# A change to a kernel

A Trainium2 kernel in raw Bass. Each change is traced through the code before it is run; then its result is given, and at the end why.

## The inputs

From the reference program:

~~~python
D_MODEL = 1024
BATCH = 1
SEQ = 512
DEPTH = 1
HEAD_DIM = 64
SB_HEADS = 8
DIL_GROUPS = ((128, 1), (512, 4), (2048, 16))
DIL_KV_HEADS = 4
DIL_Q_HEADS = DIL_KV_HEADS * len(DIL_GROUPS)
D_FF = 2816
ROPE_THETA = 10000.0
RMS_EPS = 1e-6
Q_BLOCK = 128
SB_W = SB_HEADS * HEAD_DIM
DQ_W = DIL_Q_HEADS * HEAD_DIM
DKV_W = DIL_KV_HEADS * HEAD_DIM
IN_SIZES = (SB_W, SB_W, SB_W, DQ_W, DKV_W, DKV_W, 2 * D_MODEL)
IN_WIDTH = SB_W * 3 + DQ_W + 2 * DKV_W + 2 * D_MODEL
kernel_name = "hybrid_stickbreak_dilated_macaron"
_drawn_inputs = setup_inputs
def setup_inputs(seed: int = 0) -> dict:
    key = jax.random.key(seed)
    ks = jax.random.split(key, 20)
    def w(k, shape, fan_in):
        return jax.random.normal(k, shape, jnp.float32) * fan_in ** -0.5
    def gain(k, shape):
        return 1.0 + 0.05 * jax.random.normal(k, shape, jnp.float32)
    L = DEPTH
    return {
        "x": jax.random.normal(ks[0], (BATCH, SEQ, D_MODEL), jnp.float32),
        "g_ffn1": gain(ks[1], (L, D_MODEL)),
        "w1_a": w(ks[2], (L, D_MODEL, D_FF), D_MODEL),
        "w3_a": w(ks[3], (L, D_MODEL, D_FF), D_MODEL),
        "w2_a": w(ks[4], (L, D_FF, D_MODEL), D_FF),
        "g_mix": gain(ks[5], (L, D_MODEL)),
        "w_in": w(ks[6], (L, D_MODEL, IN_WIDTH), D_MODEL),
        "b_gate": 0.01 * jax.random.normal(ks[7], (L, 2 * D_MODEL), jnp.float32),
        "w_sb_out": w(ks[8], (L, SB_W, D_MODEL), SB_W),
        "w_dil_out": w(ks[9], (L, DKV_W, D_MODEL), DKV_W),
        "w_o": w(ks[10], (L, D_MODEL, D_MODEL), D_MODEL),
        "g_ffn2": gain(ks[11], (L, D_MODEL)),
        "w1_b": w(ks[12], (L, D_MODEL, D_FF), D_MODEL),
        "w3_b": w(ks[13], (L, D_MODEL, D_FF), D_MODEL),
        "w2_b": w(ks[14], (L, D_FF, D_MODEL), D_FF),
        "g_final": gain(ks[15], (D_MODEL,)),
    }
def setup_inputs(seed=0):
    import zlib
    import numpy as np
    out = dict(_drawn_inputs(seed))
    spreads = {}
    factors = {'b_gate': 31.981, 'g_ffn2': 3.006}
    for name, (base, spread) in spreads.items():
        noise = np.random.default_rng([zlib.crc32(name.encode()), seed]).standard_normal(out[name].shape)
        drawn = base * np.exp(spread * noise) if base else spread * noise
        out[name] = __import__('jax').numpy.asarray(drawn.astype(out[name].dtype))
    for name, factor in factors.items():
        out[name] = (out[name] * factor).astype(out[name].dtype)
    return out
~~~

## The kernel

This version passes the check below. Parts that the changes do not touch are left out, as marked.

~~~python
from contextlib import ExitStack
import numpy as np
import concourse.bass as bass
from concourse import mybir
P = 128
SEQ = 512
D = 1024
KD = D // P
FF = 2816
NF = FF // P
CHUNKS = ((0, 8), (8, 8), (16, 6))
HD = 64
SB_PAIRS = 4
DL_PAIRS = 2
NG = 3
DIL = 4
BLK = SEQ // P
EPS = 1e-6
NEG = -1e30
RING = 4
FFN_UNITS = 3 * NF + 2
FFN_A = 0
MIX = 2 * NF + len(CHUNKS) * KD
MIX_UNITS = 3 * SB_PAIRS + (NG + 2) * DL_PAIRS
GATE = MIX + MIX_UNITS
END = GATE + KD
WO = END + 3 * KD
FFN_B = WO + KD
UNITS = FFN_B + 2 * NF + len(CHUNKS) * KD
DL_FILL = (2, 1, 2, 1, 2, 1, 2, 2, 1, 2, 1, 2, 1, 2, 1, 2)
START_STEPS = ([("x", 0)] + [("w", (u, 0)) for u in range(RING)] + [("x", k) for k in range(1, KD // 2)]
# ... lines 32 to 34 left out
END_COLS = ((0, 1024), (1024, 512), (1536, 256))
SB_BANKS = (((1, 0), (3, 384)), ((2, 0),), ((0, 0),))
SB_WIDTH = (512, 256, 512)
SB_AT = (0, 512, 768)
def chunk_base(base, c):
    return base + sum(2 * n + KD for _, n in CHUNKS[:c])
def unit_width(u):
    for base in (FFN_A, FFN_B):
        for c, (_, n) in enumerate(CHUNKS):
            at = chunk_base(base, c) + 2 * n
            if at <= u < at + KD:
                return n * P
    if END <= u < WO:
        return END_COLS[(u - END) % 3][1]
    return KD * P
def sb_block(i):
    for b, parts in enumerate(SB_BANKS):
        for blk, col in parts:
            if blk == i:
                return b, col
def mix_schedule():
# ... lines 56 to 58 left out
    def fill(n):
        for _ in range(n):
            half, u = halves.pop(0)
            s.append((half, u))
            if half == "Ua" and MIX < u <= GATE:
                s.append(("fin", u - 1))
            if half == "Ub" and u >= GATE:
                held.append(u)
        if ("dpv", 1) in s:
            while held:
                s.append(("gate", held.pop(0)))
# ... lines 70 to 83 left out
    for n, (j, r) in enumerate(blocks):
# ... lines 85 to 90 left out
        fill(1)
        if r == 0 and j:
            s.append(("dpv", j - 1))
        s.append(("dturn", (j, r)))
        s.append(("dlo", (j, r)))
        if r == 0 and j:
            s.append(("dy", j - 1))
    s.append(("dpv", 2 * DL_PAIRS - 1))
# ... lines 99 to 101 left out
MIX_STEPS = mix_schedule()
FINS = [w for kind, w in MIX_STEPS if kind == "fin"]
def mix_kind(u):
    n = u - MIX
    if n < 3 * SB_PAIRS:
        return ("q", "k", "v")[n % 3], n // 3, 0
    n -= 3 * SB_PAIRS
    g = n % (NG + 2)
    return ("rq" if g < NG else ("rk", "rv")[g - NG]), n // (NG + 2), min(g, NG - 1)
ROPES = [u for u in FINS if mix_kind(u)[0] in ("rq", "rk")]
TURNED = [u for u in FINS if mix_kind(u)[0] not in ("q", "k")]
def build(nc, A, out):
    F32, F32R, BF16 = mybir.dt.float32, mybir.dt.float32r, mybir.dt.bfloat16
    ALU, ACT, AX = mybir.AluOpType, mybir.ActivationFunctionType, mybir.AxisListType
    ctx = ExitStack()
    with ctx:
        def sb(name, shape, dt=F32, where=ctx):
            return where.enter_context(nc.sbuf_tensor(name, shape, dt))
        def sem(name):
            return ctx.enter_context(nc.semaphore(name))
# ... lines 122 to 176 left out
                def dl_buffers(jp, where):
                    dq_hi[jp] = sb(f"dq_hi{jp}", [P, NG, SEQ], F32R, where)
                    dq_lo[jp] = sb(f"dq_lo{jp}", [P, NG, SEQ], F32R, where)
                    dk_hi[jp] = sb(f"dk_hi{jp}", [P, SEQ], F32R, where)
                    dk_lo[jp] = sb(f"dk_lo{jp}", [P, SEQ], F32R, where)
                    dv_hi[jp] = sb(f"dv_hi{jp}", [P, DIL, P], F32R, where)
                    dv_lo[jp] = sb(f"dv_lo{jp}", [P, DIL, P], F32R, where)
# ... lines 184 to 198 left out
        acc = [ctx.enter_context(nc.psum_tensor(f"acc{i}", [P, SEQ], F32)) for i in range(RING)]
        pair_bank = ctx.enter_context(nc.psum_tensor("pair_bank", [P, 2 * SEQ], F32))
        bank = [pair_bank[:, 0:SEQ], pair_bank[:, SEQ:2 * SEQ]]
        bank += [ctx.enter_context(nc.psum_tensor(f"bank{i}", [P, SEQ], F32))[:] for i in (2, 3)]
# ... lines 203 to 209 left out
        wlo_done = sem("wlo_done")
        unit_done = sem("unit_done")
# ... lines 212 to 247 left out
        p_done = sem("p_done")
        p_step = sem("p_step")
        pt_turned = sem("pt_turned")
        pt_hi_done = sem("pt_hi_done")
        pt_split = sem("pt_split")
        dpv_done = sem("dpv_done")
        yd_hi_done = sem("yd_hi_done")
        yd_done = sem("yd_done")
        gate_done = sem("gate_done")
        merge_step = sem("merge_step")
        mg_hi_done = sem("mg_hi_done")
        mg_lo_done = sem("mg_lo_done")
        y_ready = sem("y_ready")
        out_stored = sem("out_stored")
        N_CONST = 10
        def half_cols(half):
            return slice(half * KD * P // 2, (half + 1) * KD * P // 2)
        def reads(u0, i):
            n = len([u for u in range(u0 % RING, u0, RING) if not MIX <= u < GATE])
            return n + i
        block = ctx.enter_context(nc.Block())
        @block.sync
        def _(sp):
            def load(u0, i, src):
                s = u0 % RING
                if u0 >= RING:
                    sp.wait_ge(wlo_done, 4 * i + (u0 - RING + 1))
                sp.dma_start(w_raw[:, s, 0:src.shape[-1]], src).then_inc(w_loaded[s], 16)
            def ffn(base, w13, w2, first):
                for c, (f0, n) in enumerate(CHUNKS):
                    u = chunk_base(base, c)
                    i0 = 0
                    if first and c == 0:
                        i0 = 1
                    if i0 == 1:
                        u += RING
                    with sp.Fori(0, n // 2 - i0) as i:
                        for j in range(4):
                            load(u + j, i, w13[4 * i + (2 * f0 + 4 * i0 + j)])
                    u += 4 * (n // 2 - i0)
                    for m in range(KD):
                        load(u + m, 0, w2[m, :, f0 * P:(f0 + n) * P])
            sp.dma_start(gains[:], A["gains"]).then_inc(gains_loaded, 16)
            for kind, w in START_STEPS:
                if kind == "x":
                    sp.dma_start(x[:, w, :], A["xT"][:, w, :]).then_inc(x_loaded[w], 16)
                elif kind == "w":
                    sp.dma_start(w_raw[:, w[0], half_cols(w[1])],
                                 A["w13a"][w[0], :, half_cols(w[1])]).then_inc((w_loaded if w[1] else half_loaded)[w[0]], 16)
            for t, name in ((bias, "bias"), (cos, "cos"), (sin, "sin"), (rot, "rot"), (identf, "identf"),
                            (trif, "trif"), (identb, "identb"), (mask_sb, "mask_sb"), (mask_g0, "mask_g0"),
                            (mask_g12, "mask_g12")):
                dst = t if name == "trif" else t[:]
                if name[0:4] == "mask" or name == "identb":
                    dst = dst.bitcast(mybir.dt.uint16)
                sp.dma_start(dst, A[name]).then_inc(const_loaded, 16)
            ffn(FFN_A, A["w13a"], A["w2a"], True)
            with sp.Fori(0, (MIX_UNITS - 2) // 4) as i:
                for j in range(4):
                    load(MIX + j, i, A["wmix"][4 * i + j])
            for u in range(GATE - 2, GATE):
                load(u, 0, A["wmix"][u - MIX])
            with sp.Fori(0, KD // 4) as i:
                for j in range(4):
                    load(GATE + j, i, A["wgate"][4 * i + j])
            with sp.Fori(0, KD // 4) as i:
                for j in range(12):
                    c, n = END_COLS[j % 3]
                    load(END + j, 3 * i, A["wend"][4 * i + j // 3, :, c:c + n])
            with sp.Fori(0, KD // 4) as i:
                for j in range(4):
                    load(WO + j, i, A["wo"][4 * i + j])
            ffn(FFN_B, A["w13b"], A["w2b"], False)
            for m in range(KD):
                sp.wait_ge(y_ready, m + 1)
                sp.dma_start(out[:, m, :], x[:, m, :]).then_inc(out_stored, 16)
            sp.wait_ge(out_stored, 16 * KD)
        @block.scalar
        def _(act):
            def split_hi(u0, i, width):
                s = u0 % RING
                act.wait_ge(w_loaded[s], 16 * i + 16 * (u0 // RING + 1))
                act.wait_ge(unit_done, 4 * i + (u0 - RING + 1))
                act.activation(w_hi[:, s, 0:width], w_raw[:, s, 0:width], ACT.Copy).then_inc(whi_done, 1)
            def square(m, n):
                if m >= 3:
                    act.wait_ge(sum_done, (KD - 1) * n + m - 2)
                dst = sq[:, m % 2, :] if m else ssum[:]
                act.activation(dst, x[:, m, :], ACT.Square).then_inc(sq_done, 1)
            def rms(n):
                act.wait_ge(mean_done, n + 1)
                act.activation(mean[:], mean[:], ACT.Sqrt).then_inc(rms_done, 1)
            def up_pair(base, fbase, c, i, tail, n_norm=None):
                for j in (0, 1):
                    u = base + 2 * j
                    for v in (u + 2, u + 3):
                        if n_norm != 0 or v >= RING:
                            split_hi(v, i, unit_width(v) if tail else KD * P)
                    if n_norm is not None and j == 0:
                        rms(n_norm)
                        act.preload_act_table_set("silu_and_others")
                    act.wait_ge(acc_read[u % RING], reads(u, i) + 1)
                    act.activation(act_gate[:, j, :], gate[:, j, :], ACT.Silu).then_inc(silu_done, 1)
                    act.wait_ge(prod_done, 2 * i + (fbase + j + 1))
                    act.activation(hid_hi[:, 2 * i + (j + c), :], prod[:, j, :], ACT.Copy).then_inc(hid_hi_done, 1)
            def ffn(base, fb, n_norm, n_next):
                for c, (f0, n) in enumerate(CHUNKS):
                    u = chunk_base(base, c)
                    lastpair = 1 if c == len(CHUNKS) - 1 else 0
                    lo = 1 if c == 0 else 0
                    if lo:
                        up_pair(u, fb + f0, 0, 0, True, n_norm)
                    with act.Fori(lo, n // 2 - lastpair) as i:
                        up_pair(u, fb + f0, 0, i, False)
                    if lastpair:
                        i = n // 2 - 1
                        up_pair(u + 4 * i, fb + f0 + 2 * i, 2 * i, 0, True)
                    u += 2 * n
                    for m in range(KD):
                        if u + m + 2 < UNITS:
                            split_hi(u + m + 2, 0, unit_width(u + m + 2))
                        if c == len(CHUNKS) - 1:
                            if m == 0:
                                act.preload_act_table_set("sqrt_and_others")
                            act.wait_ge(acc_read[(u + m) % RING], reads(u + m, 0) + 1)
                            square(m, n_next)
            act.preload_act_table_set("sqrt_and_others")
            act.wait_ge(gains_loaded, 16)
            for kind, w in START_STEPS:
                if kind == "x":
                    act.wait_ge(x_loaded[w], 16)
                    act.activation(xg_hi[:, w, :], x[:, w, :], ACT.Copy,
                                   scale=gains[:, 0, w:w + 1]).then_inc(xg_hi_done, 1)
                elif kind == "sq":
                    square(w, 0)
                else:
                    (u, half) = w
                    act.wait_ge((w_loaded if half else half_loaded)[u], 16)
                    act.activation(w_hi[:, u, half_cols(half)], w_raw[:, u, half_cols(half)],
                                   ACT.Copy).then_inc(whi_done if half else half_hi_done, 1)
            ffn(FFN_A, 0, 0, 1)
            for kind, w in MIX_STEPS:
                if kind == "Ua":
                    split_hi(w + 2, 0, unit_width(w + 2))
                elif kind == "norm":
                    rms(w)
                    act.preload_act_table_set("natural_log_exp_and_others")
                elif kind == "gate":
                    act.wait_ge(acc_read[w % RING], reads(w, 0) + 1)
                    act.wait_ge(hbias_made, 1)
                    act.activation(gsb[:, w - GATE, :], gsb[:, w - GATE, :], ACT.Tanh, scale=0.5,
                                   bias=hbias[:, 0, w - GATE:w - GATE + 1]).then_inc(gate_done, 1)
                elif kind == "fin":
                    what, pair, g = mix_kind(w)
                    n = w - MIX
                    if what in "qk":
                        act.wait_ge(raw_done, n + 1)
                        dst = (sq_hi if what == "q" else sk_hi)[:, pair % 2, :]
                        src = raw[:, w % 2, :]
                    elif what in ("rq", "rk"):
                        act.wait_ge(rope_step, 3 * (ROPES.index(w) + 1))
                        dst = dq_hi[pair][:, g, :] if what == "rq" else dk_hi[pair][:]
                        src = roped[:]
                    else:
                        act.wait_ge(turned, TURNED.index(w) + 1)
                        if what == "v":
                            dst = sv_hi[:, pair % 2, :, :]
                            src = acc[w % RING][:].rearrange("p (b c) -> p b c", b=BLK)
                        else:
                            dst = dv_hi[pair][:]
                            src = acc[w % RING][:].rearrange("p (b c) -> p b c", b=DIL)
                    if what == "q" or what == "k":
                        if pair >= 2 and what == "q":
                            act.wait_ge(z_done, 3 * (2 * pair - 2))
                    if what == "v" and pair >= 2:
                        act.wait_ge(pv_done, 2 * pair - 2)
                    if what == "rq" and g == 0 and pair == 1:
                        act.wait_ge(pv_done, 2 * SB_PAIRS)
                    act.activation(dst, src, ACT.Copy).then_inc(op_hi_done, 1)
                elif kind == "scores":
                    for b in range(3):
                        t = 3 * w + b
                        e = ebuf[:, SB_AT[b]:SB_AT[b] + SB_WIDTH[b]]
                        act.wait_ge(z_done, t + 1)
                        if w:
                            act.wait_ge(a_split, 3 * (w - 1) + b + 1)
                        act.activation(e, bank[b][:, 0:SB_WIDTH[b]], ACT.Abs).then_inc(soft_step, 1)
                        act.wait_ge(soft_step, 3 * t + 1)
                        act.activation(e, e, ACT.Exp, scale=-1.0).then_inc(soft_step, 1)
                        act.wait_ge(soft_step, 3 * t + 2)
                        act.activation(e, e, ACT.Ln, bias=1.0).then_inc(soft_step, 1)
                elif kind == "suffix":
                    if w == 2 * SB_PAIRS - 1:
                        act.preload_act_table_set("exp_and_others")
                    for b in range(3):
                        act.wait_ge(suffix_done, 3 * w + b + 1)
                        act.activation(ebuf[:, SB_AT[b]:SB_AT[b] + SB_WIDTH[b]], bank[b][:, 0:SB_WIDTH[b]],
                                       ACT.Exp).then_inc(a_done, 1)
                elif kind == "y":
                    rows = slice(HD * (w % 2), HD * (w % 2) + HD)
                    act.wait_ge(pv_done, w + 1)
                    act.activation(ys_hi[rows, w // 2, :], bank[3][rows, :], ACT.Copy).then_inc(ys_hi_done, 1)
                elif kind == "dscores":
                    n = DIL * w[0] + w[1]
                    act.wait_ge(max_step, 2 * (n + 1))
                    if n >= 2:
                        act.wait_ge(pt_turned, n - 1)
                    if n == 0:
                        act.wait_ge(pv_done, 2 * SB_PAIRS)
                    act.activation(prob[:, n % 2, :], pair_bank[:, 0:6 * P], ACT.Exp,
                                   bias=stats[:, n % 2, 1:2], scale=HD ** -0.5,
                                   accum_out=stats[:, n % 2, 2:3]).then_inc(p_done, 1)
                elif kind == "dturn":
                    j, r = w
                    n = DIL * j + r
                    act.wait_ge(pt_turned, n + 1)
                    if r == 0 and j:
                        act.wait_ge(dpv_done, j)
                    act.activation(pT_hi[:, :, r * P:(r + 1) * P], bank[2].rearrange("p (b c) -> p b c", b=DIL),
                                   ACT.Copy).then_inc(pt_hi_done, 1)
                elif kind == "dy":
                    rows = slice(HD * (w % 2), HD * (w % 2) + HD)
                    act.wait_ge(dpv_done, w + 1)
                    act.activation(yd_hi[rows, w // 2, :].rearrange("c (p r) -> c r p", r=DIL),
                                   bank[3][rows, :].rearrange("c (r p) -> c r p", r=DIL),
                                   ACT.Copy).then_inc(yd_hi_done, 1)
            for i in range(KD // 4):
                for j in range(12):
                    v = END + 12 * i + j + 2
                    split_hi(v, 0, unit_width(v))
                    m = 4 * i + j // 3
                    if j % 3 == 0:
                        act.wait_ge(acc_read[(END + j) % RING], reads(END + j, 3 * i) + 1)
                        act.activation(gdl[:, j // 3 % 2, :], gdl[:, j // 3 % 2, :], ACT.Tanh, scale=0.5,
                                       bias=hbias[:, 1, m:m + 1]).then_inc(gate_done, 1)
                    if j % 3 == 2:
                        act.wait_ge(merge_step, m + 1)
                        act.activation(mg_hi[:, m, :], part[:, 0, :], ACT.Copy, scale=0.5).then_inc(mg_hi_done, 1)
            for m in range(KD):
                split_hi(WO + m + 2, 0, KD * P)
                if m == 0:
                    act.preload_act_table_set("sqrt_and_others")
                act.wait_ge(acc_read[(WO + m) % RING], reads(WO + m, 0) + 1)
                square(m, 2)
            ffn(FFN_B, NF, 2, 3)
            act.wait_ge(mean_done, 4)
            act.activation(col[:], col[:], ACT.Sqrt).then_inc(rms_done, 1)
        @block.vector
        def _(dve):
            def split_lo(u0, i, width):
                s = u0 % RING
                dve.wait_ge(whi_done, 4 * i + (u0 + 1))
                dve.wait_ge(unit_done, 4 * i + (u0 - RING + 1))
                dve.tensor_tensor(w_lo[:, s, 0:width], w_raw[:, s, 0:width], w_hi[:, s, 0:width].bitcast(F32),
                                  ALU.subtract).then_inc(wlo_done, 1)
            def prep(m, n):
                g = gains[:, n, m:m + 1]
                if n:
                    dve.tensor_scalar(xg_hi[:, m, :], x[:, m, :], g, None, ALU.mult).then_inc(xg_hi_done, 1)
                dve.wait_ge(xg_hi_done, KD * n + m + 1)
                dve.scalar_tensor_tensor(xg_lo[:, m, :], x[:, m, :], g, xg_hi[:, m, :].bitcast(F32),
                                         ALU.mult, ALU.subtract).then_inc(xg_lo_done, 1)
            def add_square(m, n):
                if m:
                    dve.wait_ge(sq_done, KD * n + m + 1)
                    if m > 1:
                        dve.wait_ge(sum_done, (KD - 1) * n + m - 1)
                    dve.tensor_tensor(ssum[:], ssum[:], sq[:, m % 2, :], ALU.add).then_inc(sum_done, 1)
            def norm(n):
                dve.wait_ge(sumsq_done, n + 1)
                dve.tensor_scalar(mean[:], bank[0], 1.0 / D, EPS, ALU.mult, ALU.add).then_inc(mean_done, 1)
                dve.wait_ge(rms_done, n + 1)
                dve.reciprocal(rstd[:], mean[:]).then_inc(rstd_done, 1)
                dve.wait_ge(rstd_done, n + 1)
            def up_pair(base, fbase, c, i, tail, n_norm=None):
                for j in (0, 1):
                    u = base + 2 * j
                    for v in (u + 2, u + 3):
                        if n_norm != 0 or v >= RING:
                            split_lo(v, i, unit_width(v) if tail else KD * P)
                    if n_norm is not None and j == 0:
                        norm(n_norm)
                    for t, dst in ((0, gate), (1, up)):
                        s = (u + t) % RING
                        dve.wait_ge(unit_done, 4 * i + (u + t + 1))
                        dve.tensor_tensor(dst[:, j, :], acc[s][:], rstd[:], ALU.mult).then_inc(acc_read[s], 1)
                    dve.wait_ge(silu_done, 2 * i + (fbase + j + 1))
                    dve.wait_ge(acc_read[s], reads(u + 1, i) + 1)
                    dve.tensor_tensor(prod[:, j, :], act_gate[:, j, :], up[:, j, :], ALU.mult).then_inc(prod_done, 1)
                    dve.wait_ge(hid_hi_done, 2 * i + (fbase + j + 1))
                    dve.tensor_tensor(hid_lo[:, 2 * i + (j + c), :], prod[:, j, :],
                                      hid_hi[:, 2 * i + (j + c), :].bitcast(F32), ALU.subtract).then_inc(hid_lo_done, 1)
            def update_x(u, m, scale):
                s = u % RING
                dve.wait_ge(unit_done, u + 1)
                dve.scalar_tensor_tensor(x[:, m, :], acc[s][:], scale, x[:, m, :], ALU.mult,
                                         ALU.add).then_inc(acc_read[s], 1)
                return s, reads(u, 0)
            def ffn(base, fb, n_norm, n_next):
                for c, (f0, n) in enumerate(CHUNKS):
                    u = chunk_base(base, c)
                    lastpair = 1 if c == len(CHUNKS) - 1 else 0
                    lo = 1 if c == 0 else 0
                    if lo:
                        up_pair(u, fb + f0, 0, 0, True, n_norm)
                    with dve.Fori(lo, n // 2 - lastpair) as i:
                        up_pair(u, fb + f0, 0, i, False)
                    if lastpair:
                        i = n // 2 - 1
                        up_pair(u + 4 * i, fb + f0 + 2 * i, 2 * i, 0, True)
                    u += 2 * n
                    for m in range(KD):
                        if u + m + 2 < UNITS:
                            split_lo(u + m + 2, 0, unit_width(u + m + 2))
                        s, before = update_x(u + m, m, 0.5)
                        if c == len(CHUNKS) - 1:
                            if n_next < 3:
                                dve.wait_ge(acc_read[s], before + 1)
                                prep(m, n_next)
                            if n_next < 3 or m < KD - 1:
                                add_square(m, n_next)
            def take_out(w):
                what, pair, g = mix_kind(w)
                if w - 2 >= MIX:
                    dve.wait_ge(op_lo_done, w - 2 - MIX + 1)
                dve.wait_ge(unit_done, w + 1)
                if what == "q":
                    dve.scalar_tensor_tensor(raw[:, w % 2, :], acc[w % RING][:], HD ** -0.5, rstd[:], ALU.mult,
                                             ALU.mult).then_inc(raw_done, 1)
                elif what == "rv":
                    dve.tensor_tensor(raw[:, w % 2, :].rearrange("c (r p) -> c p r", r=DIL),
                                      acc[w % RING][:].rearrange("c (p r) -> c p r", r=DIL),
                                      rstd[:].rearrange("c (p r) -> c p r", r=DIL), ALU.mult).then_inc(raw_done, 1)
                else:
                    dve.tensor_tensor(raw[:, w % 2, :], acc[w % RING][:], rstd[:], ALU.mult).then_inc(raw_done, 1)
            dve.memset(ones[:], 1.0).then_inc(consts_made, 1)
            dve.wait_ge(gains_loaded, 16)
            for kind, w in START_STEPS:
                if kind == "x":
                    dve.wait_ge(x_loaded[w], 16)
                    prep(w, 0)
                elif kind == "sq":
                    add_square(w, 0)
                else:
                    (u, half) = w
                    dve.wait_ge(whi_done if half else half_hi_done, u + 1)
                    dve.tensor_tensor(w_lo[:, u, half_cols(half)], w_raw[:, u, half_cols(half)],
                                      w_hi[:, u, half_cols(half)].bitcast(F32),
                                      ALU.subtract).then_inc(wlo_done if half else half_lo_done, 1)
            dve.wait_ge(const_loaded, 16 * N_CONST)
            dve.tensor_scalar(hbias[:], bias[:], 0.5, None, ALU.mult).then_inc(hbias_made, 1)
            dve.memset(negones[:].bitcast(F32), -1.0).then_inc(consts_made, 1)
            dve.tensor_copy(tri[:], trif).then_inc(consts_made, 1)
            dve.wait_ge(consts_made, 3)
            ffn(FFN_A, 0, 0, 1)
            for kind, w in MIX_STEPS:
                if kind == "Ua":
                    split_lo(w + 2, 0, unit_width(w + 2))
                elif kind == "norm":
                    norm(w)
                    take_out(MIX)
                elif kind == "gate":
                    dve.wait_ge(unit_done, w + 1)
                    dve.wait_ge(dpv_done, 2)
                    dve.tensor_tensor(gsb[:, w - GATE, :], acc[w % RING][:], rstd[:],
                                      ALU.mult).then_inc(acc_read[w % RING], 1)
                elif kind == "Ub":
                    if MIX < w < GATE:
                        take_out(w)
                elif kind == "fin":
                    what, pair, g = mix_kind(w)
                    n = w - MIX
                    fin = n + 1
                    src = raw[:, w % 2, :]
                    if what in "qk":
# ... lines 623 to 675 left out
                        dve.tensor_tensor(spA_lo[:, cols], ebuf[:, cols], spA_hi[:, cols].bitcast(F32),
                                          ALU.subtract).then_inc(a_split, 1)
                elif kind == "y":
                    rows = slice(HD * (w % 2), HD * (w % 2) + HD)
                    dve.wait_ge(ys_hi_done, w + 1)
                    dve.tensor_tensor(ys_lo[rows, w // 2, :], bank[3][rows, :], ys_hi[rows, w // 2, :].bitcast(F32),
                                      ALU.subtract).then_inc(ys_done, 1)
                elif kind == "dscores":
                    j, r = w
                    n = DIL * j + r
                    t = stats[:, n % 2, :]
                    dve.wait_ge(ds_done, n + 1)
                    dve.tensor_reduce(t[:, 0:1], pair_bank[:, 0:6 * P], AX.X, ALU.max).then_inc(max_step, 1)
                    dve.wait_ge(max_step, 2 * n + 1)
                    dve.tensor_scalar(t[:, 1:2], t[:, 0:1], -HD ** -0.5, None, ALU.mult).then_inc(max_step, 1)
                elif kind == "dadd":
                    j, r = w
                    n = DIL * j + r
                    t = stats[:, n % 2, :]
                    p = prob[:, n % 2, :]
                    own = p[:, r * P:(r + 1) * P]
                    dve.wait_ge(p_done, n + 1)
                    dve.reciprocal(t[:, 3:4], t[:, 2:3]).then_inc(p_step, 1)
                    dve.wait_ge(p_step, 4 * n + 1)
                    dve.tensor_scalar(p[:, 0:SEQ], p[:, 0:SEQ], t[:, 3:4], None, ALU.mult).then_inc(p_step, 1)
                    for g in (1, 2):
                        dve.wait_ge(p_step, 4 * n + 1 + g)
                        dve.scalar_tensor_tensor(own, p[:, SEQ + (g - 1) * P:SEQ + g * P], t[:, 3:4], own,
                                                 ALU.mult, ALU.add).then_inc(p_step, 1)
                elif kind == "dlo":
                    j, r = w
                    n = DIL * j + r
                    if r == 0 and j:
                        dve.wait_ge(dpv_done, j)
                    dve.wait_ge(pt_hi_done, n + 1)
                    dve.tensor_tensor(pT_lo[:, :, r * P:(r + 1) * P], bank[2].rearrange("p (b c) -> p b c", b=DIL),
                                      pT_hi[:, :, r * P:(r + 1) * P].bitcast(F32), ALU.subtract).then_inc(pt_split, 1)
                elif kind == "dy":
                    rows = slice(HD * (w % 2), HD * (w % 2) + HD)
                    dve.wait_ge(yd_hi_done, w + 1)
                    natural = lambda t: t[rows, w // 2, :].rearrange("c (p r) -> c r p", r=DIL)
                    dve.tensor_tensor(natural(yd_lo), bank[3][rows, :].rearrange("c (r p) -> c r p", r=DIL),
                                      natural(yd_hi).bitcast(F32), ALU.subtract).then_inc(yd_done, 1)
            for i in range(KD // 4):
                for j in range(12):
                    u, v = END + j, END + 12 * i + j + 2
                    s = u % RING
                    m = 4 * i + j // 3
                    split_lo(v, 0, unit_width(v))
                    dve.wait_ge(unit_done, 12 * i + (u + 1))
                    if j % 3 == 0:
                        dve.tensor_tensor(gdl[:, j // 3 % 2, :], acc[s][:], rstd[:], ALU.mult).then_inc(acc_read[s], 1)
                    elif j % 3 == 1:
                        if m:
                            dve.wait_ge(mg_lo_done, m)
                        dve.scalar_tensor_tensor(part[:, 0, :], gsb[:, m, :], 1.0, acc[s][:], ALU.add,
                                                 ALU.mult).then_inc(acc_read[s], 1)
                    else:
                        dve.wait_ge(gate_done, m + (KD + 1))
                        dve.scalar_tensor_tensor(part[:, 1, :], gdl[:, j // 3 % 2, :], 1.0, acc[s][:], ALU.add,
                                                 ALU.mult).then_inc(acc_read[s], 1)
                        dve.wait_ge(acc_read[s], reads(u, 3 * i) + 1)
                        dve.wait_ge(acc_read[(u - 1) % RING], reads(u - 1, 3 * i) + 1)
                        dve.tensor_tensor(part[:, 0, :], part[:, 0, :], part[:, 1, :], ALU.add).then_inc(merge_step, 1)
                        dve.wait_ge(merge_step, m + 1)
                        dve.wait_ge(mg_hi_done, m + 1)
                        dve.scalar_tensor_tensor(mg_lo[:, m, :], part[:, 0, :], 0.5, mg_hi[:, m, :].bitcast(F32),
                                                 ALU.mult, ALU.subtract).then_inc(mg_lo_done, 1)
            for m in range(KD):
                split_lo(WO + m + 2, 0, KD * P)
                s, before = update_x(WO + m, m, 1.0)
                dve.wait_ge(acc_read[s], before + 1)
                prep(m, 2)
                add_square(m, 2)
            ffn(FFN_B, NF, 2, 3)
            dve.wait_ge(sumsq_done, 4)
            dve.tensor_scalar(col[:], bank[2][:, 0:BLK], 1.0 / D, EPS, ALU.mult, ALU.add).then_inc(mean_done, 1)
            dve.wait_ge(rms_done, 4)
            dve.reciprocal(col[:], col[:]).then_inc(rstd_done, 1)
            dve.wait_ge(rstd_done, 4)
            for b in range(BLK):
                dve.tensor_scalar(diag[:, b * P:(b + 1) * P], identf[:], col[:, b:b + 1], None,
                                  ALU.mult).then_inc(diag_done, 1)
            dve.wait_ge(spread_done, 1)
            for m in range(KD):
                dve.scalar_tensor_tensor(x[:, m, :], x[:, m, :], gains[:, 3, m:m + 1], bank[0], ALU.mult,
                                         ALU.mult).then_inc(y_ready, 1)
        @block.tensor
        def _(pe):
            def product(o, w_h, w_l, r_h, r_l, first, last, check=False):
                pe.matmul(o, w_h, r_h, start=first, stop=False, skip_group_check=check)
                pe.matmul(o, w_h, r_l, start=False, stop=False, skip_group_check=check)
                return pe.matmul(o, w_l, r_h, start=False, stop=last, skip_group_check=check)
            def bank_free(u0, i):
                last = u0 - RING
                if last < 0:
                    return
                if not MIX <= last < GATE:
                    pe.wait_ge(acc_read[u0 % RING], reads(u0, i))
                    return
                kind = mix_kind(last)[0]
                if kind in ("q", "k"):
                    pe.wait_ge(raw_done, last - MIX + 1)
                elif kind in ("rq", "rk"):
                    pe.wait_ge(rope_step, 3 * ROPES.index(last) + 2)
                else:
                    pe.wait_ge(op_lo_done, last - MIX + 1)
            def unit(u0, i, rhs, ks, before=None, half=None):
                s = u0 % RING
                n = len(ks)
                lo, hi = {None: (0, n), 0: (0, n // 2), 1: (n // 2, n)}[half]
                if half != 1 or u0 < RING:
                    pe.wait_ge(wlo_done, 4 * i + (u0 + 1))
                    bank_free(u0, i)
                for k in range(lo, hi):
                    if before:
                        before(k)
                    r_h, r_l = rhs(ks[k])
                    mm = product(acc[s][:], w_hi[:, s, k * P:(k + 1) * P], w_lo[:, s, k * P:(k + 1) * P], r_h, r_l,
                                 k == 0, k == n - 1)
                if half != 0:
                    mm.then_inc(unit_done, 1)
            xg = lambda k: (xg_hi[:, k, :], xg_lo[:, k, :])
            hid = lambda k: (hid_hi[:, k, :], hid_lo[:, k, :])
            K8 = list(range(KD))
            def norm(n):
                pe.wait_ge(sum_done, (KD - 1) * (n + 1))
                pe.matmul(bank[0], ones[:], ssum[:], start=True, stop=True).then_inc(sumsq_done, 1)
            def ffn(base, fb, n_norm):
                for c, (f0, n) in enumerate(CHUNKS):
                    u = chunk_base(base, c)
                    lo = 0
                    if c == 0:
                        lo = 1
                        if n_norm:
                            unit(u, 0, xg, K8, lambda k: pe.wait_ge(xg_lo_done, KD * n_norm + k + 1))
                            norm(n_norm)
                            for j in (1, 2, 3):
                                unit(u + j, 0, xg, K8)
                        else:
                            for k in range(KD // 2):
                                pe.wait_ge(xg_lo_done, k + 1)
                                for j in range(RING):
                                    if k == 0:
                                        pe.wait_ge(half_lo_done, j + 1)
                                    cols = slice(k * P, (k + 1) * P)
                                    product(acc[j][:], w_hi[:, j, cols], w_lo[:, j, cols], *xg(k), k == 0, False)
                            for j in range(RING):
                                unit(u + j, 0, xg, K8, lambda k: pe.wait_ge(xg_lo_done, k + 1), half=1)
                                if j == 1:
                                    norm(n_norm)
                    with pe.Fori(lo, n // 2) as i:
                        for j in range(4):
                            unit(u + j, i, xg, K8)
                    u += 2 * n
                    ks = list(range(n))
                    for m in range(4):
                        unit(u + m, 0, hid, ks, (lambda k: pe.wait_ge(hid_lo_done, fb + f0 + k + 1)) if m == 0 else None)
                    for m in range(4, 8):
                        unit(u + m, 0, hid, ks)
            pe.wait_ge(consts_made, 1)
            ffn(FFN_A, 0, 0)
            for kind, w in MIX_STEPS:
                if kind == "Ua":
                    unit(w, 0, xg, K8, (lambda k: pe.wait_ge(xg_lo_done, KD + k + 1)) if w == MIX else None, half=0)
                elif kind == "Ub":
                    unit(w, 0, xg, K8, (lambda k: pe.wait_ge(xg_lo_done, KD + k + 1)) if w == MIX else None, half=1)
                elif kind == "norm":
                    norm(w)
                elif kind == "fin":
                    what, pair, g = mix_kind(w)
                    if what in "qk":
                        continue
                    pe.wait_ge(raw_done, w - MIX + 1)
                    if what in ("rq", "rk"):
                        pe.matmul(acc[w % RING][:], rot[:], raw[:, w % 2, :], start=True, stop=True).then_inc(turned, 1)
                    else:
                        for b in range(BLK):
                            mm = pe.transpose(acc[w % RING][:, b * P:(b + 1) * P], raw[:, w % 2, b * P:(b + 1) * P],
                                              identf[:])
                        mm.then_inc(turned, 1)
                elif kind == "scores":
                    hp, a = w // 2, w % 2
                    rows = slice(HD * a, HD * a + HD)
                    pe.wait_ge(op_lo_done, 3 * hp + 2)
                    if w == 0:
                        pe.wait_ge(mean_done, 2)
                        pe.wait_ge(consts_made, 3)
                        pe.wait_ge(const_loaded, 16 * N_CONST)
                    for b, parts in enumerate(SB_BANKS):
                        if w:
# ... lines 867 to 955 left out
            for part_sum, sm, count in ((ssum[:], sum_done, 3 * (KD - 1) + KD - 2), (sq[:, (KD - 1) % 2, :], sq_done, 4 * KD)):
                pe.wait_ge(sm, count)
                for b in range(BLK):
                    last = sm is sq_done and b == BLK - 1
                    mm = pe.matmul(bank[2][:, b:b + 1], part_sum[:, b * P:(b + 1) * P], ones[:, 0:1],
                                   start=sm is sum_done and b == 0, stop=last, skip_group_check=True)
            mm.then_inc(sumsq_done, 1)
            for b in range(BLK):
# ... lines 964 to 983 left out
    def bf16_bits(v):
        return (np.asarray(v, np.float32).view(np.uint32) >> 16).astype(np.uint16)
# ... lines 986 to 996 left out
def kernel(**inputs):
# ... lines 998 to 1000 left out
    def units(w):
        k, m = w.shape
        return w.reshape(k // P, P, m // P, P).transpose(2, 1, 0, 3).reshape(m // P, P, k)
    def pairs(w1, w3):
        return np.stack([units(w1), units(w3)], 1).reshape(2 * NF, P, D)
    win = units(a["w_in"][0])
    SBT, DQT = SB_PAIRS, NG * DL_PAIRS
# ... lines 1008 to 1028 left out
    A = {n: nc.dram_tensor("in_" + n, v.shape, mybir.dt.from_np(v.dtype), kind="ExternalInput").ap()
         for n, v in arrays.items()}
    out = nc.dram_tensor("out", (P, KD, SEQ), mybir.dt.float32, kind="ExternalOutput").ap()
# ... lines 1032 to 1036 left out
~~~

## The check

Each version is built for the chip and then run in the instruction-level simulator with its race detector on. The run must end, and the outputs must be finite and agree with the reference within bounds. A version can fail by a data race, a semaphore race, a deadlock, NaN or inf, wrong values, a read of memory that it has not written, or a refusal by the build. The simulator fills memory that was never written with NaN and refuses most reads of bytes that still belong to an earlier tile.

## Change 1, to the kernel above

~~~diff
--- before.py
+++ after.py
@@ -340,9 +340,11 @@
             def up_pair(base, fbase, c, i, tail, n_norm=None):
                 for j in (0, 1):
                     u = base + 2 * j
-                    for v in (u + 2, u + 3):
-                        if n_norm != 0 or v >= RING:
-                            split_hi(v, i, unit_width(v) if tail else KD * P)
+                    ahead = (u + 2, u + 3)
+                    if n_norm == 0:
+                        ahead = (RING + j,)
+                    for v in ahead:
+                        split_hi(v, i, unit_width(v) if tail else KD * P)
                     if n_norm is not None and j == 0:
                         rms(n_norm)
                         act.preload_act_table_set("silu_and_others")
@@ -522,9 +524,11 @@
             def up_pair(base, fbase, c, i, tail, n_norm=None):
                 for j in (0, 1):
                     u = base + 2 * j
-                    for v in (u + 2, u + 3):
-                        if n_norm != 0 or v >= RING:
-                            split_lo(v, i, unit_width(v) if tail else KD * P)
+                    ahead = (u + 2, u + 3)
+                    if n_norm == 0:
+                        ahead = (RING + j,)
+                    for v in ahead:
+                        split_lo(v, i, unit_width(v) if tail else KD * P)
                     if n_norm is not None and j == 0:
                         norm(n_norm)
                     for t, dst in ((0, gate), (1, up)):
~~~

### Trace

1. The diff, hunk by hunk.
   - Hunk 1 (scalar `up_pair`): for `n_norm == 0` the look-ahead tuple becomes `(RING + j,)`, so j=0 splits unit 4 and j=1 splits unit 5. Otherwise it stays `(u + 2, u + 3)`. Touched: `w_raw`, `w_hi` slots 0 and 1, `whi_done`, and waits on `w_loaded` and `unit_done`.
   - Hunk 2 (vector `up_pair`): the same tuple for `split_lo`. Touched: `w_lo` slots 0 and 1, `wlo_done`, and its place relative to `norm(0)` and the reads of `acc[0]`, `acc[1]`.

2. Which units did the old code split in this call, and in what order? With base 0, j=0 offered v=2,3, both below RING and skipped. Then j=1 offered v=4,5, both taken. The new code takes 4 in j=0 and 5 in j=1. Total and order are unchanged: `whi_done` and `wlo_done` still go 4, 5, 6. With `n_norm` None or 2 the tuple is the old one, and the old filter was true there. The next call, Fori trip i=1, takes v=2,3 as units 6,7, then v=4,5 as units 8,9. No unit is skipped or repeated.

3. Scalar side, j=0: can `split_hi(4, 0, 1024)` hang? It waits `w_loaded[0] >= 16*(4//4+1) = 32` and `unit_done >= 1`. The sync engine loads unit 4 behind `wlo_done >= 1`, which the start steps supply. `unit_done` 1 comes from the second half of unit 0 on the tensor engine, which waits only on start-step work (`wlo_done >= 1`, `xg_lo_done`). Nothing here needs `rms(0)`. The scalar engine then reaches `rms(0)`, waiting `mean_done >= 1`.

4. Vector side, j=0: `split_lo(4)` waits `whi_done >= 5` and `unit_done >= 1`. Both come without `norm(0)`. `norm(0)` follows, needing `sumsq_done >= 1`. The tensor engine posts it after unit 1, with `sum_done >= 7` from the start steps. No cycle closes, so a deadlock is not found in this place.

5. Are the weight slots free when rewritten? Slot 0 of `w_hi` and `w_lo` is last read by unit 0, and `unit_done >= 1` means its last matmul completed; matmuls complete in program order by the Trainium skill's TensorE page. Slot 1 for unit 5 waits `unit_done >= 2`. Both writes are covered.

6. What lets the tensor engine begin unit 4? Its chunk 0 runs `with pe.Fori(lo, n // 2) as i` with lo=1, calling `unit(u + j, i, xg, K8)` with u=0. For j=0, i=1 that is u0=0:
   - `pe.wait_ge(wlo_done, 4 * i + (u0 + 1))` gives `wlo_done >= 5`.
   - `bank_free(0, 1)` computes `last = u0 - RING = -4` and returns at `if last < 0: return`, so no `acc_read` wait is made.
   
   The first matmul then has `k == 0`, so start is true, and it writes `acc[0]`. Therefore `wlo_done` is the only guard on that PSUM bank besides queue order.

7. What did `wlo_done >= 5` imply before? The old vector queue was: `norm(0)`; read `acc[0]` into `gate`; read `acc[1]` into `up`; wait `silu_done`; `dve.wait_ge(acc_read[s], reads(u + 1, i) + 1)` with s=1; product; low half; then `split_lo(4)`. The fifth increment thus came after the read of `acc[0]` had been through the silu handshake: the scalar engine waits `acc_read[0]` before Silu, and the vector engine waits `silu_done`. The bank was protected by this placement.

8. What does it imply now? The vector queue is: `split_lo(4)` (increment 5); `norm(0)`, which waits for `sumsq_done`, then `rms_done`, then `rstd_done`; then `dve.wait_ge(unit_done, 1)` and the read of `acc[0][:]`. The increment precedes the read. The tensor engine, after unit 3, needs only `wlo_done >= 5`. Could another wait force it behind the read?
   - Unit 2 waits `wlo_done >= 3` and unit 3 waits 4, both from the start steps, with `xg_lo_done` at most 8.
   - `norm(0)` on that engine waits `sum_done`, also from the start steps.
   - Unit 4 itself passes no `before` function, as shown by `unit(u + j, i, xg, K8)`.
   
   None depends on `rstd_done` or `acc_read[0]`. In the other direction, the read waits `unit_done >= 1`, which orders it after unit 0 but not before unit 4. So the matmul write of `acc[0]` by unit 4 and the vector read of unit 0's sum in `acc[0]` have no ordering path. They are on the same bank and the same partitions.

9. How does it look in time? Units 2 and 3 give the tensor engine some work while the norm chain runs, so the read may often come first. That is timing only. On other timing unit 4 overwrites unit 0's gate product, or both engines touch the bank at once, which the Trainium skill's PSUM page names a bank collision. The missing edge exists on every schedule.

10. Do neighbouring banks share the fault? Unit 5 uses u0=1, i=1 and needs `wlo_done >= 6`, posted by `split_lo(5)` in j=1. That is behind the j=0 reads and behind the wait on `acc_read[1]`, so `acc[1]` is covered. Units 6 and 7 need 7 and 8, posted in trip i=1, j=0, after trip 0's reads of `acc[2]` and `acc[3]`; the j=1 wait on `acc_read[3]` and the silu handshake close these. A middle trip, i=2: unit 8 needs `wlo_done >= 9`, posted in trip i=1, j=1, after `acc[0]` was read in its j=0. In the last trip, i=3, unit 12 needs 13, posted in trip i=2, j=1, likewise. Later chunks have u0 >= 24 and do wait on `acc_read`. Only `acc[0]` for unit 4 is exposed.

11. Weighing. No new operand, shape or buffer is introduced, and steps 3 and 4 find no hang. Left-out lines do not hold the definitions of `unit`, `bank_free` or either `up_pair`. The one fault is certain as an absent ordering: unit 4's first matmul against the vector read of `acc[0]`. Wrong values would be a timing-dependent consequence, ranked below it. The forecast is a data race on `acc[0]` reported by the detector.

Verdict before the run: it fails with a data race (chance of passing: 4 in 100).

### Result

The version failed with a data race.

~~~text
PsumBankConflict: PSUM bank conflict (core 0): DVE READ(acc0) and the earlier PE WRITE(acc0) both use PSUM bank 0, partitions 0-31, and nothing orders them: the earlier instruction is PE instruction #98 and engine DVE is only synchronized with PE instructions through #73.
Prior Instruction I-4307 :  PE Matmult wait:S[wlo_done]>=R[PE_tmp_4304] out=[dt.float32@acc0_set:[[512, 128], [1, 512]]] in=[dt.float32r@xg_hi_set:[[4096, 128], [1, 512]], dt.float32r@w_hi_set:[[4096, 128], [1, 128]]] start_tensor_calc=True stop_tensor_calc=False tile_size=(128, 128) tile_position=(0, 0) 
Current Instruction I-2149 : DVE TensorTensor wait:S[unit_done]>=1 out=[dt.float32@gate_set:[[1024, 128], [1, 512]]] in=[dt.float32@acc0_set:[[512, 128], [1, 512]], dt.float32@rstd_set:[[512, 128], [1, 512]]] op=AluOpType.mult  update:S[acc_read0]++1
~~~

## Trying a fix

Steps 6 and 8 found it: PE #98 is unit 4's first matmul into `acc0`, guarded by `wlo_done` alone; DVE is synchronized only through #73, the `norm(0)` matmul. The tensor engine must wait for the first `acc_read[0]` before its loop; the early splits can stay.

~~~diff
--- before.py
+++ after.py
@@ -829,4 +829,5 @@
                                 if j == 1:
                                     norm(n_norm)
+                            pe.wait_ge(acc_read[0], 1)
                     with pe.Fori(lo, n // 2) as i:
                         for j in range(4):
~~~

The read of `acc[0]` posts `acc_read[0]` = 1, and the new wait holds unit 4 behind it. The next increment needs unit 4, so the count is unambiguous. That read needs only units 0 and 1 and the `norm(0)` matmul, all issued before the wait, so no cycle closes. Banks 1 to 3 stay covered by `wlo_done` 6, 7 and 8. The remaining risk is an ordering hidden behind the first report, which seems small. Chance of passing: 93 in 100.

The patched version passed the check.

The run confirms that one wait on `acc_read[0]` ends the race without a deadlock; the patched version was not run on a chip. It cures the fault and keeps unit 4's early split on both engines, giving up unit 4's freedom to start before the read. "That read needs only" is false: it also stands behind `split_lo(4)`, thus `whi_done` 5 and unit 4's load. `bank_free` is another place to mend.

## Why change 1 failed

A matmul that writes a PSUM bank must be ordered against another engine's access to that bank in the same 32-partition quadrant, and where it overwrites a value it must come after that value's last read. The message names the missing order; the code shows that the read has to come first. In the passing kernel the fifth `wlo_done` increment stood in j=1, behind the bank's read, the silu handshake and the `acc_read[1]` wait. On a chip the outcome would depend on timing: by the PSUM page the two accesses can collide with wrong data, and a completed overwrite loses unit 0's sum.

The trace in hindsight. The forecast was right. Steps 6 and 8 decided it, and both hold: `bank_free` returns early, and the increment to 5 precedes the read with no other wait to hold unit 4 back. Step 9 guessed that the read "may often come first"; in this run the matmul write was the earlier one. The message settles the doubt whether a hidden wait orders the pair, and the patched version passes with that one edge added.

To carry over. When a change moves a look-ahead increment earlier, list every resource that its waiter takes as free. Where a loop passes a base index, check that a guard such as `last < 0` looks at the real unit and not only at that base.
